# A change to a kernel

A Trainium2 kernel in Tile for eight cores. Each change is traced through the code before it is run; then its result is given, and at the end why.

## The inputs

From the reference program:

~~~python
D_MODEL = 2048
BATCH = 1
SEQ = 256
DEPTH = 2
GRID_W = 64
CTX_LEN = 256
N_MIXERS = 2
MIXER_MLA = 0
MIXER_FOURIER = 1
N_MLA_LAYERS = (DEPTH + 1) // 2
N_FNO_LAYERS = DEPTH // 2
N_HEADS = 16
Q_LORA = 512
KV_LORA = 512
QK_NOPE = 128
QK_ROPE = 64
V_DIM = 128
ROPE_BASE = 10000.0
Q_BLOCK = 128
SM_SCALE = (QK_NOPE + QK_ROPE) ** -0.5
FNO_GROUPS = 8
FNO_GROUP_DIM = D_MODEL // FNO_GROUPS
D_FF = 5632
CONV_W = 3
NORM_EPS = 1e-6
N_MOD = 6
kernel_name = "hybrid_mla_fnet_convffn_dit"
_drawn_inputs = setup_float32
def setup_float32(seed: int = 0) -> dict:
    key = jax.random.key(0)
    ks = jax.random.split(key, 20)
    nrm = jax.random.normal
    f32 = jnp.float32
    D = D_MODEL
    return {
        "x": nrm(ks[0], (BATCH, SEQ, D), f32),
        "c": nrm(ks[1], (BATCH, D), f32),
        "ctx": nrm(ks[2], (BATCH, CTX_LEN, D), f32),
        "c_ctx": nrm(ks[3], (D,), f32),
        "ada_w": nrm(ks[4], (DEPTH, D, N_MOD * D), f32) * D ** -0.5,
        "ada_b": nrm(ks[5], (DEPTH, N_MOD * D), f32) * 0.02,
        "norm1_g": 1.0 + 0.02 * nrm(ks[6], (DEPTH, D), f32),
        "norm2_g": 1.0 + 0.02 * nrm(ks[7], (DEPTH, D), f32),
        "mla_w_dqkv": nrm(ks[8], (N_MLA_LAYERS, D, Q_LORA + KV_LORA + QK_ROPE), f32) * D ** -0.5,
        "mla_q_norm_g": 1.0 + 0.02 * nrm(ks[9], (N_MLA_LAYERS, Q_LORA), f32),
        "mla_kv_norm_g": 1.0 + 0.02 * nrm(ks[10], (N_MLA_LAYERS, KV_LORA), f32),
        "mla_w_uq": nrm(ks[11], (N_MLA_LAYERS, Q_LORA, N_HEADS * (QK_NOPE + QK_ROPE)), f32) * Q_LORA ** -0.5,
        "mla_w_ukv": nrm(ks[12], (N_MLA_LAYERS, KV_LORA, N_HEADS * (QK_NOPE + V_DIM)), f32) * KV_LORA ** -0.5,
        "mla_w_o": nrm(ks[13], (N_MLA_LAYERS, N_HEADS * V_DIM, D), f32) * (N_HEADS * V_DIM) ** -0.5,
        "fno_w": nrm(ks[14], (N_FNO_LAYERS, D, D), f32) * D ** -0.5,
        "ffn_w_up": nrm(ks[15], (DEPTH, D, 2 * D_FF), f32) * D ** -0.5,
        "ffn_conv_w": nrm(ks[16], (DEPTH, CONV_W, 2 * D_FF), f32) * CONV_W ** -0.5,
        "ffn_conv_b": nrm(ks[17], (DEPTH, 2 * D_FF), f32) * 0.02,
        "ffn_w_down": nrm(ks[18], (DEPTH, D_FF, D), f32) * D_FF ** -0.5,
        "final_norm_g": 1.0 + 0.02 * nrm(ks[19], (D,), f32),
    }
def setup_float32(seed=0):
    import zlib
    import numpy as np
    out = dict(_drawn_inputs(seed))
    spreads = {}
    factors = {'norm1_g': 6.941,
     'norm2_g': 2.841,
     'mla_q_norm_g': 8.0,
     'mla_kv_norm_g': 8.0,
     'ffn_conv_b': 3.589,
     'final_norm_g': 2.922}
    for name, (base, spread) in spreads.items():
        noise = np.random.default_rng([zlib.crc32(name.encode()), seed]).standard_normal(out[name].shape)
        drawn = base * np.exp(spread * noise) if base else spread * noise
        out[name] = __import__('jax').numpy.asarray(drawn.astype(out[name].dtype))
    for name, factor in factors.items():
        out[name] = (out[name] * factor).astype(out[name].dtype)
    return out
def setup_inputs():
    return {k: jnp.asarray(v).astype(jnp.bfloat16) for k, v in setup_float32(0).items()}
~~~

## The kernel

This version passes the check below. Parts that the changes do not touch are left out, as marked.

~~~python
import numpy as np
import ml_dtypes
import concourse.bass as bass
import concourse.tile as tile
from concourse import mybir
BF = mybir.dt.bfloat16
F32 = mybir.dt.float32
F16 = mybir.dt.float16
ALU = mybir.AluOpType
ACTF = mybir.ActivationFunctionType
AX = mybir.AxisListType
DEP = mybir.DependencyInfo(mybir.DependencyClass.Sync, mybir.DependencyReason.DATA)
G8 = [list(range(8))]
A8 = ("core_a", "core_b", "hbm")
D = 2048
EPS = 1e-6
DFF = 5632
FF = DFF // 8
SM = 192 ** -0.5
CAP = 800000
def input_shard_spec():
    return {
# ... lines 23 to 34 left out
def _tables():
# ... lines 36 to 50 left out
    ident = np.eye(128)
# ... lines 52 to 54 left out
    C, S = np.cos(th) / 16.0, np.sin(th) / 16.0
# ... lines 56 to 60 left out
class _K:
    def __init__(self, tc, ins, outs):
        self.tc, self.nc, self.ins, self.outs = tc, tc.nc, ins, outs
        self.loads = []
        self.ncoll = 0
    def load(self, out, in_):
        i = self.nc.sync.dma_start(out=out, in_=in_)
        n = 2
        for d in out.shape:
            n *= d
        tot = n
        for prev, m in reversed(self.loads):
            tot += m
            if tot > CAP:
                self.tc.add_manual_dep(i.ins, prev.ins.name, DEP, reason="window")
                break
        self.loads.append((i, n))
        return i
    def coll(self, outs, sems):
        self.ncoll += 1
        return self.tc.collective(replica_groups=G8, shared_outs=outs, sems=sems)
    def run(self):
        tc, nc, ins = self.tc, self.nc, self.ins
        early_np, trig_np, late_np = _tables()
        early_d = nc.inline_tensor(early_np, name="early_tab")
        trig_d = nc.inline_tensor(trig_np, name="trig_tab")
        late_d = nc.inline_tensor(late_np, name="late_tab")
        import contextlib
        with contextlib.ExitStack() as st:
            P = lambda name, bufs=1: st.enter_context(tc.sbuf_pool(name=name, bufs=bufs))
            self.cp = P("const")
            self.wp = P("weights")
            self.tp = P("work", 2)
            self.psp = st.enter_context(tc.psum_pool(name="ps", bufs=6))
            self.psm = st.enter_context(tc.psum_pool(name="psm", bufs=1))
            ET = mybir.EngineType
            with tc.manual_schedule(engines={ET.PE, ET.Activation, ET.DVE, ET.Pool, ET.SP}):
                self.body(early_d, trig_d, late_d)
    def mm(self, shape=(128, 512), dt=F32):
        return self.psp.tile(list(shape), dt, name="mm", tag="mm")
    def sm(self, shape, dt=F32):
        return self.psm.tile(list(shape), dt, name="smt", tag="smt", bufs=2)
    def warm(self, n):
        ps = self.sm([128, 256])
        for _ in range(2 * n):
            self.nc.tensor.matmul(ps[:], self.fill[:, 0:128], self.fill[:], start=True, stop=True)
    def body(self, early_d, trig_d, late_d):
        tc, nc, ins = self.tc, self.nc, self.ins
        cp, wp, tp = self.cp, self.wp, self.tp
        V, A, T, PL = nc.vector, nc.scalar, nc.tensor, nc.gpsimd
        T_ = lambda shape, dt, name, tag=None: cp.tile(list(shape), dt, name=name, tag=tag or name)
        pid = nc.sync.partition_id()
        xtok = T_([128, 2, 2, 256], BF, "xtok")
        for g, nm in ((1, "x"), (0, "ctx")):
# ... lines 115 to 117 left out
        ident, rotT = early[:, 0:128], early[:, 128:256]
        cosT, sinT = trig[:, 0:256], trig[:, 256:512]
        rc_ = T_([32, 128], BF, "rows_c")
        PL.dma_start(out=rc_[0:16, :], in_=ins["c"].rearrange("o (k p) -> (o k) p", p=128))
        PL.dma_start(out=rc_[16:32, :], in_=ins["c_ctx"].rearrange("(k p) -> k p", p=128))
        A.dma_start(out=early[:], in_=early_d[:, :])
        rows = T_([28, 128], BF, "rows")
        rowsB = T_([14, 128], BF, "rowsB")
        PL.dma_start(out=rows[0:4, :], in_=ins["norm1_g"].rearrange("l (t p) -> (l t) p", p=128))
        gpid = PL.partition_id()
# ... lines 128 to 135 left out
        pls = [wp.tile([128, 8, 192 + 64 * i], F16, name=f"pl{i}", tag=f"dnw{i}", bufs=1) for i in range(2)]
        rc1 = [wp.tile([128, 8, 192 + 64 * i], F16, name=f"rc1{i}", tag="dnw2" if i else "late", bufs=1) for i in range(2)]
        G = {}
        ada = {}
        def load_ada(l, m):
            w = wp.tile([128, 16, 256], BF, name="adaw", tag="adaw", bufs=3)
            src = ins["ada_w"][l, :, m * 2048 : (m + 1) * 2048][:, bass.ds(pid * 256, 256)]
            src = src.rearrange("(k p) n -> p k n", p=128)
            for q in range(4):
                self.load(w[:, q * 4 : q * 4 + 4, :], src[:, q * 4 : q * 4 + 4, :])
            ada[l, m] = w
        load_ada(0, 1)
        load_ada(0, 0)
        wdq = wp.tile([128, 2, 1152], BF, name="wdq")
        dsrc = ins["mla_w_dqkv"].rearrange("o (t p) n -> p (o t) n", p=128)
        for t in range(2):
            self.load(wdq[:, t, 0:1088], dsrc[:, t, :])
        self.load(wdq[:, :, 1088:1152], dsrc[:, :, 1024:1088])
        wuq = wp.tile([128, 4, 384], BF, name="wuq")
        usrc = ins["mla_w_uq"].rearrange("o (t p) n -> p (o t) n", p=128)
        for h in range(2):
            self.load(wuq[:, :, h * 128 : (h + 1) * 128], usrc[:, :, h * 192 : h * 192 + 128])
            self.load(wuq[:, :, 256 + h * 64 : 320 + h * 64], usrc[:, :, h * 192 + 128 : h * 192 + 192])
        wukv = wp.tile([128, 4, 512], BF, name="wukv")
        ksrc = ins["mla_w_ukv"].rearrange("o (t p) n -> p (o t) n", p=128)
        for q in range(2):
            self.load(wukv[:, q * 2 : q * 2 + 2, :], ksrc[:, q * 2 : q * 2 + 2, :])
        trig_o = T_([128, 2, 32], F16, "trig_o")
        nc.sync.dma_start(out=trig[:], in_=trig_d[:, :])
        for i in range(2):
            nc.sync.dma_start(out=trig_o[:, i, :], in_=trig_d[:, i * 256 : (i + 1) * 256][:, bass.ds(pid * 32, 32)])
        def load_col(w, src):
            for q in range(4):
                self.load(w[:, q * 4 : q * 4 + 4, :], src[:, q * 4 : q * 4 + 4, :])
        load_ada(0, 2)
        load_ada(0, 4)
        wo = wp.tile([128, 16, 256], BF, name="wo", tag="wo", bufs=1)
        load_col(wo, ins["mla_w_o"].rearrange("o (t p) n -> p (o t) n", p=128))
        up, dn = {}, {}
        dnt = wp.tile([128, 2048], BF, name="dnt")
        def load_upA(l):
            src = ins["ffn_w_up"][l]
            w = wp.tile([128, 16, 768], BF, name="upA", tag="upA", bufs=1)
            for q in range(8):
                for h in range(2):
                    s = src[q * 256 : (q + 1) * 256, h * DFF : (h + 1) * DFF][:, bass.ds(pid * FF, 384)]
                    self.load(w[:, q * 2 : q * 2 + 2, h * 384 : (h + 1) * 384], s.rearrange("(t p) n -> p t n", p=128))
            up[l, 0] = w
        def load_upB(l):
            src = ins["ffn_w_up"][l]
            w = wp.tile([128, 16, 640], BF, name="upB", tag="upB", bufs=1)
            for q in range(8):
                s = src[q * 256 : (q + 1) * 256, 0:DFF][:, bass.ds(pid * FF + 384, 320)]
                self.load(w[:, q * 2 : q * 2 + 2, 0:320], s.rearrange("(t p) n -> p t n", p=128))
                if q % 2:
                    sq = src[(q - 1) * 256 : (q + 1) * 256, DFF : 2 * DFF]
                    s = sq[:, bass.ds(pid * FF + 384, 256)]
                    self.load(w[:, q * 2 - 2 : q * 2 + 2, 384:640], s.rearrange("(t p) n -> p t n", p=128))
                    s = sq[:, bass.ds(pid * FF + 640, 64)]
                    self.load(w[:, q * 2 - 2 : q * 2 + 2, 320:384], s.rearrange("(t p) n -> p t n", p=128))
            up[l, 1] = w
        def load_dn(l):
            src = ins["ffn_w_down"][l]
            ws = []
            for jj in range(3):
                w = wp.tile([128, 2 if jj < 2 else 1, 2048], BF, name="dnw", tag=f"dnw{jj}", bufs=1)
                for q in range(2 if jj < 2 else 1):
                    j = jj * 2 + q
                    for c in range(2):
                        cs_ = slice(c * 1024, (c + 1) * 1024)
                        self.load(w[:, q, cs_], src[j * 128 : (j + 1) * 128, cs_])
                    ws.append(w[:, q, :])
            self.load(dnt[0:64, :], src[640:704, :])
            ws.append(dnt[:])
            dn[l] = ws
# ... lines 211 to 224 left out
        cs = T_([128, 16, 2], F16, "cs")
# ... lines 226 to 229 left out
        V.tensor_tensor(ssp[:, 4:8], sst[:], ssp[:, 0:4], ALU.subtract)
        with self.coll([ssx[:]], 1) as cc:
            inc = cc.remote_dma_broadcast_einops(ssx[:], ssp[:], remote_sem=cc.sems[0], repeat="R p f -> S p R f")
            cc.wait_inc(cc.sems[0], inc, acquire=[ssx[:]])
        vec = T_([128, 28], F32, "vec")
        vecB = T_([128, 14], F32, "vecB")
        n1g = lambda l: vec[:, 2 * l : 2 + 2 * l]
        n2g = lambda l: vecB[:, 2 * l : 2 + 2 * l]
# ... lines 238 to 241 left out
        mods = {}
        gps = {}
        def gemv_mm(l, m, both=False):
            w = ada[l, m]
            n = 2 if both else 1
            ps = self.sm([128, 2, 2])
            for t in range(2):
                for k in range(16):
                    T.matmul(ps[:, t, 0:n], w[:, k, t * 128 : (t + 1) * 128], cs[:, k, 0:n],
                             start=k == 0, stop=k == 15)
            gps[l, m] = ps
        def gemv_add(l, m, both=False, out=None):
            ps = gps[l, m]
            o = out if out is not None else T_([128, 2, 2], F32, f"mod{l}{m}")
            b = adabv[:, l, m, :]
            if both:
                V.tensor_tensor(o[:], ps[:], b.unsqueeze(2).broadcast_to([128, 2, 2]), ALU.add)
            else:
                V.tensor_tensor(o[:, :, 0], ps[:, :, 0], b, ALU.add)
            mods[l, m] = o
            return o
        def gemv(l, m, both=False, out=None):
            gemv_mm(l, m, both)
            return gemv_add(l, m, both, out)
        def gvec(l, m, g, name, both=False, k=float(D) ** 0.5):
            o = mods[l, m]
            r = T_([128, 2, 2], F32, name)
            gs = T_([128, 2], F32, name + "s")
            V.tensor_scalar(gs[:], g, k, None, ALU.mult)
            for t in range(2):
                n = 2 if both else 1
                V.tensor_scalar(r[:, t, 0:n], o[:, t, 0:n], 1.0, gs[:, t : t + 1], ALU.add, ALU.mult)
            return r
        gemv_mm(0, 1, both=True)
# ... lines 276 to 278 left out
        gemv_add(0, 1, both=True)
# ... lines 280 to 291 left out
                A.activation(xn[:, i, :], src, ACTF.Copy, scale=r1t[:, i : i + 1])
            else:
                V.tensor_scalar(xn[:, i, :], src, r1t[:, i : i + 1], None, ALU.mult)
        sh1 = gemv(0, 0, both=True)
        hs = T_([128, 2, 512], F16, "hs")
        xps_ = []
        for t in range(2):
# ... lines 299 to 304 left out
        sh1 = gemv(0, 0, both=True)
# ... lines 306 to 308 left out
        with self.coll([r[:] for r in rc1], 2) as cc:
# ... lines 310 to 333 left out
                incs.append(cc.remote_dma_broadcast_einops(rc1[i][:], pls[i][:], remote_sem=cc.sems[i],
                                                           rearrange="R p S f -> S p R f"))
            inc0, inc = incs
            PL.dma_start(out=rowsB[4:8, :], in_=ins["mla_q_norm_g"].rearrange("l (t p) -> (l t) p", p=128))
            PL.dma_start(out=rowsB[8:12, :], in_=ins["mla_kv_norm_g"].rearrange("l (t p) -> (l t) p", p=128))
            PL.dma_start(out=rowsB[0:4, :], in_=ins["norm2_g"].rearrange("l (t p) -> (l t) p", p=128))
            PL.dma_start(out=rowsB[12:14, :], in_=ins["final_norm_g"].rearrange("(t p) -> t p", p=128))
            xT = T_([128, 2, 256], BF, "xT")
            xps = self.mm([128, 2, 256], BF)
            for s in range(2):
                for t in range(2):
                    T.transpose(xps[:, t, s * 128 : (s + 1) * 128], xtok[:, 1, s, t * 128 : (t + 1) * 128], ident)
            V.tensor_copy(xT[:], xps[:])
            cc.wait_inc(cc.sems[0], inc0, acquire=[rc1[0][:]])
            cc.wait_inc(cc.sems[1], inc, acquire=[rc1[1][:]])
        load_ada(0, 3)
        load_upA(0)
# ... lines 351 to 355 left out
        late = wp.tile([128, 2048], BF, name="late", tag="late", bufs=1)
# ... lines 357 to 359 left out
        load_ada(1, 4)
        fno = wp.tile([128, 16, 256], BF, name="fno", tag="wo", bufs=1)
        load_col(fno, ins["fno_w"].rearrange("o (t p) n -> p (o t) n", p=128))
        load_upA(1)
        load_upB(1)
        load_ada(1, 3)
        load_ada(1, 5)
        rc2 = T_([128, 8, 448], F16, "rc2", "B0")
        with self.coll([rc2[:]], 1) as cc:
# ... lines 369 to 409 left out
                            cg[:].rearrange("p (j g) i -> p j (g i)", g=3),
                            psR[:].unsqueeze(1).broadcast_to([128, 4, 96]), ALU.mult)
            inc = cc.remote_dma_broadcast_einops(rc2[:], m2[:], remote_sem=cc.sems[0], repeat="R p f -> S p R f")
            cc.wait_inc(cc.sems[0], inc, acquire=[rc2[:]])
        qrz = {}
        for h in range(2):
            qrz[h] = T_([128, 256], F16, f"qrz{h}")
            PL.memset(qrz[h][:], 0.0)
        PL.memset(act[64:128, 5, :], 0.0)
        PL.memset(dnt[64:128, :], 0.0)
        gemv(0, 2)
        gemv(0, 4)
        self.warm(8)
        G2 = gvec(0, 4, n2g(0), "G2_0")
        cvr = T_([8, 1408], BF, "cvr")
        for (nm, r0, n) in (("ffn_conv_w", 0, 6), ("ffn_conv_b", 6, 2)):
            src = ins[nm]
            src = src.rearrange("l k (h f) -> (l k) h f", h=2) if n == 6 else src.rearrange("l (h f) -> l h f", h=2)
            PL.dma_start(out=cvr[r0 : r0 + n, 0:1280].rearrange("a (h f) -> a h f", h=2),
                         in_=src[:, :, bass.ds(gpid * FF, 640)])
            PL.dma_start(out=cvr[r0 : r0 + n, 1280:1408].rearrange("a (h f) -> a h f", h=2),
                         in_=src[:, :, bass.ds(gpid * FF + 640, 64)])
        cq = lambda j: rc2[:, :, j * 96 : j * 96 + 32]
        ckv = lambda j: rc2[:, :, j * 96 + 32 : j * 96 + 96]
        qn, kn = {}, {}
# ... lines 435 to 439 left out
        def qproj(h):
            ps = self.mm([128, 256])
            for j in range(4):
                T.matmul(ps[:], wuq[:, j, h * 128 : (h + 1) * 128], cq(j), start=j == 0, stop=j == 3)
            qn[h] = T_([128, 256], F16, f"qn{h}")
            V.tensor_copy(qn[h][:], ps[:])
        def kproj(h):
            ps = self.mm()
            for j in range(4):
                T.matmul(ps[:], wukv[:, j, h * 256 : h * 256 + 128], ckv(j), start=j == 0, stop=j == 3)
            kn[h] = T_([128, 512], F16, f"kn{h}")
            A.copy(kn[h][:], ps[:])
# ... lines 452 to 455 left out
        t1 = tp.tile([128, 256], F32, name="t1", bufs=1)
        t2 = tp.tile([128, 256], F32, name="t2", bufs=1)
# ... lines 458 to 462 left out
        qproj(1)
        kproj(1)
        vt = T_([128, 4, 256], BF, "vt", "xtok")
        ckvc = T_([128, 4, 8, 64], F16, "ckvc", "S1")
        for j in range(4):
            V.tensor_copy(ckvc[:, j, :, :], ckv(j))
        vr = lambda j: wukv[:, j, :].rearrange("p (h f) -> p h f", h=2)[:, :, 128:256]
        oall = [T_([128, 8, 256], BF, f"oall{h}", f"A{h}") for h in range(2)]
        om = [T_([128, 256], BF, f"om{h}") for h in range(2)]
# ... lines 472 to 474 left out
        def scores(b):
            h, qt = b
            ps = self.mm()
            qs = slice(qt * 128, (qt + 1) * 128)
            T.matmul(ps[:], qn[h][:, qs], kn[h][:], start=True, stop=False)
            T.matmul(ps[:], qrz[h][:, qs], rc2[:, :, 384:448], start=False, stop=True)
            pss[b] = ps
        def soft1(b):
            mx = tp.tile([128, 1], F32, name="mx", bufs=4)
            V.tensor_reduce(mx[:], pss[b][:], AX.X, ALU.max)
            nm = tp.tile([128, 1], F32, name="nm", bufs=4)
            V.tensor_scalar(nm[:], mx[:], -SM, None, ALU.mult)
            p = tp.tile([128, 512], BF, name="p", bufs=4)
            su = tp.tile([128, 1], F32, name="su", bufs=4)
            A.activation(p[:], pss[b][:], ACTF.Exp, bias=nm[:], scale=SM, accum_out=su[:])
            ps_[b], nms[b] = p, su
        def soft2(b):
            ri = tp.tile([128, 1], F32, name="ri", bufs=4)
            V.reciprocal(ri[:], nms[b][:])
            dg = tp.tile([128, 128], BF, name="dg", bufs=4)
            V.tensor_scalar(dg[:], ident, ri[:], None, ALU.mult)
            dgs[b] = dg
        def soft3(b):
            h, qt = b
            pt = self.mm([128, 4, 128])
            for kt in range(4):
                T.matmul(pt[:, kt, :], ps_[b][:, kt * 128 : (kt + 1) * 128], dgs[b][:], start=True, stop=True)
            qs = slice(qt * 128, (qt + 1) * 128)
            (A.copy if qt else V.tensor_copy)(pTs[h][:, :, qs], pt[:])
        vps_ = {}
        def vproj(kp):
            ps = self.mm([128, 2, 256])
            for k2 in range(2):
                kt = kp * 2 + k2
                for j in range(4):
                    T.matmul(ps[:, k2, :], ckvc[:, j, 2 * kt : 2 * kt + 2, :], vr(j),
                             start=j == 0, stop=j == 3)
            vps_[kp] = ps
        def vcopy(kp):
            A.copy(vt[:, kp * 2 : kp * 2 + 2, :], vps_[kp][:])
        with self.coll([o[:] for o in oall], 2) as cc:
            for b in blocks:
                scores(b)
            vproj(0)
            vproj(1)
            self.warm(3)
            soft1((0, 0))
            soft1((0, 1))
            soft2((0, 0))
# ... lines 524 to 539 left out
            for h in range(2):
                cc.wait_inc(cc.sems[h], inc, acquire=[oall[h][:]])
        A.activation(dum[:, 3:4], dum[:, 2:3], ACTF.Silu)
        gemv(0, 3)
        self.warm(5)
        cvv = T_([128, 11, 8], F32, "cvv")
        cvp = self.sm([128, 11, 8], BF)
# ... lines 547 to 556 left out
        def colproj(w, src):
            pp = [self.mm([128, 256]) for _ in range(2)]
            for h in range(2):
                for t in range(2):
                    for r in range(8):
                        T.matmul(pp[t][:], w[:, 2 * r + h, t * 128 : (t + 1) * 128], src[h][:, r, :],
                                 start=h == 0 and r == 0, stop=h == 1 and r == 7)
            return pp
        def ssq_tok(sq):
            ps = self.sm([128, 2])
            for s in range(2):
                for t in range(2):
                    T.matmul(ps[:, s : s + 1], sq[:, t, s * 128 : (s + 1) * 128], ones[:, 0:1],
                             start=t == 0, stop=t == 1)
            return ps
        def rstd_tok(view, name):
            tot = T_([128, 2], F32, name + "t")
            V.tensor_reduce(tot[:], view.rearrange("p r s -> p s r"), AX.X, ALU.add)
            r = T_([128, 2], F32, name)
            tote = T_([128, 2], F32, name + "e")
            V.tensor_scalar(tote[:], tot[:], D * EPS, None, ALU.add)
            PL.tensor_tensor(r[:], tote[:], mhalf[:, 0:2], ALU.pow)
            return r
        pays = {}
        def ffn_prep(l, shm):
            pays[l] = [T_([128, 258], BF, f"h2p{l}{t}") for t in range(2)]
            for t in range(2):
                V.memset(pays[l][t][:, 257:258], 0.0)
                V.tensor_copy(pays[l][t][:, 256:257], shm[:, t, 0:1])
        def ffn(l, pp, g1, res, x, Gm, gate, out, gap1, gap2):
            pay = pays[l]
            rcv = [T_([128, 8, 258], BF, f"h2r{l}{t}", f"{'BA'[l]}{t}") for t in range(2)]
            ssr_ = T_([128, 8, 2], BF, f"ssr{l}")
            ssy = T_([128, 2], BF, f"ssy{l}")
            sq = tp.tile([128, 2, 256], BF, name="sqx", tag="sqx")
# ... lines 592 to 612 left out
            def up_mm(ct, t):
                if t == 0:
                    ups[ct] = self.mm([128, 257])
                g, o = (0, (ct % 2) * 384 + (ct // 2) * 128) if ct < 6 else (1, (0, 384, 128, 512, 256)[ct - 6])
                for r in range(8):
                    T.matmul(ups[ct][:], up[l, g][:, 2 * r + t, o : o + 128], rcv[t][:, r, 0:257],
                             start=t == 0 and r == 0, stop=t == 1 and r == 7)
# ... lines 620 to 627 left out
            def conv1(ct):
                ps = ups[ct]
                v = tp.tile([128, 258], F32, name="vt_", bufs=3)
                V.tensor_tensor(v[:, 1:257], ps[:, 0:256], rb[:], ALU.mult)
                V.tensor_scalar(v[:, 0:258:257], ps[:, 256:257].broadcast_to([128, 2]), -1.0, None, ALU.mult)
                bb = tp.tile([128, 1], F32, name="bb", bufs=4)
                V.scalar_tensor_tensor(bb[:], ps[:, 256:257], csum[l][:, ct : ct + 1], cb_(l, ct), ALU.mult, ALU.add)
                a0 = tp.tile([128, 256], F32, name="a0", bufs=3)
                A.activation(a0[:], v[:, 1:257], ACTF.Identity, scale=cw_(l, 1, ct), bias=bb[:])
                st[ct] = (v, a0)
            def conv2(ct):
                v, a0 = st[ct]
                a1 = tp.tile([128, 256], F32, name="a1", bufs=2)
                V.scalar_tensor_tensor(a1[:], v[:, 0:256], cw_(l, 0, ct), a0[:], ALU.mult, ALU.add)
                a2 = tp.tile([128, 256], BF, name="a2", bufs=5)
                V.scalar_tensor_tensor(a2[:], v[:, 2:258], cw_(l, 2, ct), a1[:], ALU.mult, ALU.add)
                sv[ct] = a2
                if ct == 10:
                    sg = tp.tile([64, 256], BF, name="sgt", bufs=1)
                    A.activation(sg[:], a2[64:128, :], ACTF.Silu)
                    sv["g"] = sg
                elif ct % 2:
                    sg = tp.tile([128, 256], BF, name="sg", bufs=2)
                    A.activation(sg[:], a2[:], ACTF.Silu)
                    sv["g"] = sg
            def conv3(ct):
                if ct == 10:
                    V.tensor_tensor(act[0:64, 5, :], sv[10][0:64, :], sv["g"][:], ALU.mult)
                elif ct % 2:
                    V.tensor_tensor(act[:, ct // 2, :], sv[ct - 1][:], sv["g"][:], ALU.mult)
# ... lines 658 to 665 left out
                    conv3(ct - 2)
                if 0 <= ct - 1 < 11:
                    conv2(ct - 1)
            yp = [T_([128, 8, 256], BF, f"yp{l}{t}", f"S{t}") for t in range(2)]
            yr = [T_([128, 8, 256], BF, f"yr{l}{t}", f"{'AB'[l]}{t}") for t in range(2)]
            Wd = dn[l]
            with self.coll([y[:] for y in yr], 2) as cc:
                dps = {}
                def down_mm(t, s2, js):
                    if js[0] == 0:
                        dps[t, s2] = self.mm([128, 2, 256])
                    ps = dps[t, s2]
                    for q in range(2):
                        f0 = (s2 * 2 + q) * 256 + t * 128
                        for j in js:
                            T.matmul(ps[:, q, :], Wd[j][:, f0 : f0 + 128], act[:, j, :],
                                     start=j == 0 and q == 0, stop=j == 5 and q == 1)
                for s2 in range(4):
                    down_mm(0, s2, (0, 1, 2, 3))
                for t in range(2):
                    for s2 in range(4):
                        if t == 0:
                            down_mm(0, s2, (4, 5))
                        else:
                            down_mm(1, s2, (0, 1, 2, 3, 4, 5))
                        (V.tensor_copy if s2 % 2 else A.copy)(yp[t][:, s2 * 2 : s2 * 2 + 2, :], dps[t, s2][:])
                    inc = cc.remote_dma_broadcast_einops(yr[t][:], yp[t][:], remote_sem=cc.sems[t],
                                                         rearrange="R p S f -> S p R f")
                for f in gap2:
                    f()
                for t in range(2):
                    cc.wait_inc(cc.sems[t], inc, acquire=[yr[t][:]])
            for t in range(2):
                ps = self.mm([128, 256])
                for r in range(8):
                    T.matmul(ps[:], ident, yr[t][:, r, :], start=r == 0, stop=r == 7)
                V.scalar_tensor_tensor(out[:, t, :], ps[:], gate[:, t, 0:1], x[:, t, :], ALU.mult, ALU.add)
        x1 = T_([128, 2, 256], F32, "x1")
        x2 = T_([128, 2, 256], F32, "x2")
        def mod1(m, g=None):
            def f():
                gemv(1, m)
                if g is not None:
                    G[m] = gvec(1, m, g, f"G{m}b")
            return f
        ffn_prep(0, mods[0, 3])
        gemv5 = T_([128, 2, 2], F32, "mod05")
        pp = colproj(wo, oall)
        ffn(0, pp, mods[0, 2], lambda t: xT[:, t, :], x1, G2, gemv5, x2,
            [lambda: gemv(0, 5, out=gemv5), mod1(1, n1g(1))], [mod1(0), mod1(2)])
        load_dn(1)
        G1b = G[1]
        sspay = T_([128, 2], BF, "sspay")
        ssr = T_([128, 8, 2], BF, "ssr")
        hf = T_([128, 2, 256], BF, "hf", "dgf")
        shf = T_([128, 2], BF, "shf")
        sqf = tp.tile([128, 2, 256], BF, name="sqx", tag="sqx")
        V.tensor_scalar(shf[:], mods[1, 0][:, :, 0], 16.0, None, ALU.mult)
        with self.coll([ssr[:]], 1) as cc:
            for t in range(2):
                A.activation(sqf[:, t, :], x2[:, t, :], ACTF.Square)
                V.tensor_scalar(hf[:, t, :], x2[:, t, :], G1b[:, t, 0:1], None, ALU.mult)
            ps = ssq_tok(sqf)
            V.tensor_copy(sspay[:], ps[:])
            inc = cc.remote_dma_broadcast_einops(ssr[:], sspay[:], remote_sem=cc.sems[0], repeat="R p f -> S p R f")
            cc.wait_inc(cc.sems[0], inc, acquire=[ssr[:]])
        csd = late[:, 0:1024].rearrange("p (t n) -> p t n", t=2)
        csn = late[:, 1024:2048].rearrange("p (t n) -> p t n", t=2)
        dps = []
        for s in range(2):
            ps = self.mm()
            for t in range(2):
                T.matmul(ps[:], hf[:, t, s * 128 : (s + 1) * 128], csd[:, t, :], start=t == 0, stop=t == 1)
            dps.append(ps)
        mod1(4, n2g(1))()
        self.warm(4)
        rtf = rstd_tok(ssr[:], "rtf")
        ab = T_([128, 2, 512], BF, "ab", "hs")
        for s in range(2):
# ... lines 745 to 750 left out
        with self.coll([f[:] for f in fall], 2) as cc:
# ... lines 752 to 762 left out
                                                     repeat="R p f -> S p R f")
            for t in range(2):
                cc.wait_inc(cc.sems[t], inc, acquire=[fall[t][:]])
        mod1(3)()
        self.warm(5)
        ffn_prep(1, mods[1, 3])
        x3 = T_([128, 2, 256], F32, "x3", "x1")
        x4 = T_([128, 2, 256], F32, "x4", "x2")
        pp = colproj(fno, fall)
        mod15 = T_([128, 2, 2], F32, "mod15")
        ffn(1, pp, mods[1, 2], lambda t: x2[:, t, :], x3, G[4], mod15, x4,
            [lambda: gemv(1, 5, out=mod15)], [])
        fg = T_([128, 2], F32, "fg")
        V.tensor_scalar(fg[:], vecB[:, 12:14], float(D) ** 0.5, None, ALU.mult)
        xg = T_([128, 2, 256], BF, "xg")
        sqf = tp.tile([128, 2, 256], BF, name="sqx", tag="sqx")
        for t in range(2):
            A.activation(sqf[:, t, :], x4[:, t, :], ACTF.Square)
            V.tensor_scalar(xg[:, t, :], x4[:, t, :], fg[:, t : t + 1], None, ALU.mult)
        fsp = T_([128, 2], BF, "fsp")
        fsr = T_([128, 8, 2], BF, "fsr")
        fp = [T_([128, 256], BF, f"fpay{s}") for s in range(2)]
        fr = [wp.tile([128, 8, 256], BF, name=f"frcv{s}", tag=f"dnw{1 + s}", bufs=1) for s in range(2)]
        with self.coll([fsr[:]] + [f[:] for f in fr], 3) as cc:
            ps = ssq_tok(sqf)
            V.tensor_copy(fsp[:], ps[:])
            i0 = cc.remote_dma_broadcast_einops(fsr[:], fsp[:], remote_sem=cc.sems[2], repeat="R p f -> S p R f")
            for s in range(2):
# ... lines 791 to 794 left out
                inc = cc.remote_dma_broadcast_einops(fr[s][:], fp[s][:], remote_sem=cc.sems[s], repeat="R p f -> S p R f")
            cc.wait_inc(cc.sems[2], i0, acquire=[fsr[:]])
            for s in range(2):
                cc.wait_inc(cc.sems[s], inc, acquire=[fr[s][:]])
        rtl = rstd_tok(fsr[:], "rtl")
        od = self.outs[0].rearrange("o (s p) (r f) -> p (o s) r f", p=128, r=8)
        for s in range(2):
            for c in range(2):
                ot = T_([128, 4, 256], BF, f"ot{s}{c}", f"S{s}" if c == 0 else f"ot{s}")
                cr = slice(4 * c, 4 * c + 4)
                if c:
                    A.activation(ot[:], fr[s][:, cr, :], ACTF.Copy, scale=rtl[:, s : s + 1])
                else:
                    V.tensor_scalar(ot[:], fr[s][:, cr, :], rtl[:, s : s + 1], None, ALU.mult)
                (A if c else nc.sync).dma_start(out=od[:, s, cr, :], in_=ot[:])
def kernel(tc: tile.TileContext, ins: dict, outs: list) -> None:
    _K(tc, ins, outs).run()
~~~

## The check

Each version is built for the chip and then run in the instruction-level simulator with its race detector on. The run must end, and the outputs must be finite and agree with the reference within bounds. A version can fail by a data race, a semaphore race, a deadlock, NaN or inf, wrong values, a read of memory that it has not written, or a refusal by the build. The simulator fills memory that was never written with NaN and refuses most reads of bytes that still belong to an earlier tile. Tile gives a tile its slot at its first write; tiles of one tag take their slots in the order in which the code first writes them, while other ready work may be reordered; a deadlock over slots is found when the kernel is built. The race detector takes semaphore waits and drains, with what follows from them, as order. Queue order serves between TensorE's matmuls and transposes, except in the row-tile case below; on another engine it does not order a compute instruction's write after an earlier compute instruction's read, whatever the distance. It also counts as data races, when nothing orders them, two engines on one PSUM bank and 32-partition quadrant, reads included; two matmuls from different row tiles of one tiling mode into one bank and quadrant; and two Pool instructions in which different Q7 cores both read or both write the same 16 partitions, the cores being counted from each operand's start partition. A wait on an engine's compute instruction covers its earlier compute instructions. Most reads of SBUF or PSUM bytes last written under another tensor's name are refused, padding included.

## Change 1, to the kernel above

~~~diff
--- before.py
+++ after.py
@@ -137,16 +137,22 @@
         rc1 = [wp.tile([128, 8, 192 + 64 * i], F16, name=f"rc1{i}", tag="dnw2" if i else "late", bufs=1) for i in range(2)]
         G = {}
         ada = {}
-        def load_ada(l, m):
-            w = wp.tile([128, 16, 256], BF, name="adaw", tag="adaw", bufs=3)
+        def load_ada(l, m, halves=False):
+            if halves:
+                hs_ = [wp.tile([128, 8, 256], BF, name="adah", tag=t, bufs=1) for t in ("wdq", "wukv")]
+                sl = lambda k: (hs_[k // 8], k % 8)
+            else:
+                w = wp.tile([128, 16, 256], BF, name="adaw", tag="adaw", bufs=3)
+                sl = lambda k: (w, k)
             src = ins["ada_w"][l, :, m * 2048 : (m + 1) * 2048][:, bass.ds(pid * 256, 256)]
             src = src.rearrange("(k p) n -> p k n", p=128)
             for q in range(4):
-                self.load(w[:, q * 4 : q * 4 + 4, :], src[:, q * 4 : q * 4 + 4, :])
-            ada[l, m] = w
+                t, o = sl(q * 4)
+                self.load(t[:, o : o + 4, :], src[:, q * 4 : q * 4 + 4, :])
+            ada[l, m] = lambda k, c: sl(k)[0][:, sl(k)[1], c * 128 : (c + 1) * 128]
         load_ada(0, 1)
         load_ada(0, 0)
-        wdq = wp.tile([128, 2, 1152], BF, name="wdq")
+        wdq = wp.tile([128, 2, 1152], BF, name="wdq", tag="wdq", bufs=1)
         dsrc = ins["mla_w_dqkv"].rearrange("o (t p) n -> p (o t) n", p=128)
         for t in range(2):
             self.load(wdq[:, t, 0:1088], dsrc[:, t, :])
@@ -156,7 +162,7 @@
         for h in range(2):
             self.load(wuq[:, :, h * 128 : (h + 1) * 128], usrc[:, :, h * 192 : h * 192 + 128])
             self.load(wuq[:, :, 256 + h * 64 : 320 + h * 64], usrc[:, :, h * 192 + 128 : h * 192 + 192])
-        wukv = wp.tile([128, 4, 512], BF, name="wukv")
+        wukv = wp.tile([128, 4, 512], BF, name="wukv", tag="wukv", bufs=1)
         ksrc = ins["mla_w_ukv"].rearrange("o (t p) n -> p (o t) n", p=128)
         for q in range(2):
             self.load(wukv[:, q * 2 : q * 2 + 2, :], ksrc[:, q * 2 : q * 2 + 2, :])
@@ -230,6 +236,10 @@
         V.tensor_tensor(ssp[:, 4:8], sst[:], ssp[:, 0:4], ALU.subtract)
         with self.coll([ssx[:]], 1) as cc:
             inc = cc.remote_dma_broadcast_einops(ssx[:], ssp[:], remote_sem=cc.sems[0], repeat="R p f -> S p R f")
+            PL.dma_start(out=rowsB[4:8, :], in_=ins["mla_q_norm_g"].rearrange("l (t p) -> (l t) p", p=128))
+            PL.dma_start(out=rowsB[8:12, :], in_=ins["mla_kv_norm_g"].rearrange("l (t p) -> (l t) p", p=128))
+            PL.dma_start(out=rowsB[0:4, :], in_=ins["norm2_g"].rearrange("l (t p) -> (l t) p", p=128))
+            PL.dma_start(out=rowsB[12:14, :], in_=ins["final_norm_g"].rearrange("(t p) -> t p", p=128))
             cc.wait_inc(cc.sems[0], inc, acquire=[ssx[:]])
         vec = T_([128, 28], F32, "vec")
         vecB = T_([128, 14], F32, "vecB")
@@ -247,7 +257,7 @@
             ps = self.sm([128, 2, 2])
             for t in range(2):
                 for k in range(16):
-                    T.matmul(ps[:, t, 0:n], w[:, k, t * 128 : (t + 1) * 128], cs[:, k, 0:n],
+                    T.matmul(ps[:, t, 0:n], w(k, t), cs[:, k, 0:n],
                              start=k == 0, stop=k == 15)
             gps[l, m] = ps
         def gemv_add(l, m, both=False, out=None):
@@ -292,7 +302,6 @@
                 A.activation(xn[:, i, :], src, ACTF.Copy, scale=r1t[:, i : i + 1])
             else:
                 V.tensor_scalar(xn[:, i, :], src, r1t[:, i : i + 1], None, ALU.mult)
-        sh1 = gemv(0, 0, both=True)
         hs = T_([128, 2, 512], F16, "hs")
         xps_ = []
         for t in range(2):
@@ -334,16 +343,18 @@
                 incs.append(cc.remote_dma_broadcast_einops(rc1[i][:], pls[i][:], remote_sem=cc.sems[i],
                                                            rearrange="R p S f -> S p R f"))
             inc0, inc = incs
-            PL.dma_start(out=rowsB[4:8, :], in_=ins["mla_q_norm_g"].rearrange("l (t p) -> (l t) p", p=128))
-            PL.dma_start(out=rowsB[8:12, :], in_=ins["mla_kv_norm_g"].rearrange("l (t p) -> (l t) p", p=128))
-            PL.dma_start(out=rowsB[0:4, :], in_=ins["norm2_g"].rearrange("l (t p) -> (l t) p", p=128))
-            PL.dma_start(out=rowsB[12:14, :], in_=ins["final_norm_g"].rearrange("(t p) -> t p", p=128))
             xT = T_([128, 2, 256], BF, "xT")
             xps = self.mm([128, 2, 256], BF)
             for s in range(2):
                 for t in range(2):
                     T.transpose(xps[:, t, s * 128 : (s + 1) * 128], xtok[:, 1, s, t * 128 : (t + 1) * 128], ident)
             V.tensor_copy(xT[:], xps[:])
+            qrz = {}
+            for h in range(2):
+                qrz[h] = T_([128, 256], F16, f"qrz{h}")
+                PL.memset(qrz[h][:], 0.0)
+            PL.memset(act[64:128, 5, :], 0.0)
+            PL.memset(dnt[64:128, :], 0.0)
             cc.wait_inc(cc.sems[0], inc0, acquire=[rc1[0][:]])
             cc.wait_inc(cc.sems[1], inc, acquire=[rc1[1][:]])
         load_ada(0, 3)
@@ -360,9 +371,9 @@
         load_ada(1, 4)
         fno = wp.tile([128, 16, 256], BF, name="fno", tag="wo", bufs=1)
         load_col(fno, ins["fno_w"].rearrange("o (t p) n -> p (o t) n", p=128))
+        load_ada(1, 3, halves=True)
         load_upA(1)
         load_upB(1)
-        load_ada(1, 3)
         load_ada(1, 5)
         rc2 = T_([128, 8, 448], F16, "rc2", "B0")
         with self.coll([rc2[:]], 1) as cc:
@@ -410,25 +421,19 @@
                             cg[:].rearrange("p (j g) i -> p j (g i)", g=3),
                             psR[:].unsqueeze(1).broadcast_to([128, 4, 96]), ALU.mult)
             inc = cc.remote_dma_broadcast_einops(rc2[:], m2[:], remote_sem=cc.sems[0], repeat="R p f -> S p R f")
+            cvr = T_([8, 1408], BF, "cvr")
+            for (nm, r0, n) in (("ffn_conv_w", 0, 6), ("ffn_conv_b", 6, 2)):
+                src = ins[nm]
+                src = src.rearrange("l k (h f) -> (l k) h f", h=2) if n == 6 else src.rearrange("l (h f) -> l h f", h=2)
+                PL.dma_start(out=cvr[r0 : r0 + n, 0:1280].rearrange("a (h f) -> a h f", h=2),
+                             in_=src[:, :, bass.ds(gpid * FF, 640)])
+                PL.dma_start(out=cvr[r0 : r0 + n, 1280:1408].rearrange("a (h f) -> a h f", h=2),
+                             in_=src[:, :, bass.ds(gpid * FF + 640, 64)])
             cc.wait_inc(cc.sems[0], inc, acquire=[rc2[:]])
-        qrz = {}
-        for h in range(2):
-            qrz[h] = T_([128, 256], F16, f"qrz{h}")
-            PL.memset(qrz[h][:], 0.0)
-        PL.memset(act[64:128, 5, :], 0.0)
-        PL.memset(dnt[64:128, :], 0.0)
-        gemv(0, 2)
-        gemv(0, 4)
-        self.warm(8)
-        G2 = gvec(0, 4, n2g(0), "G2_0")
-        cvr = T_([8, 1408], BF, "cvr")
-        for (nm, r0, n) in (("ffn_conv_w", 0, 6), ("ffn_conv_b", 6, 2)):
-            src = ins[nm]
-            src = src.rearrange("l k (h f) -> (l k) h f", h=2) if n == 6 else src.rearrange("l (h f) -> l h f", h=2)
-            PL.dma_start(out=cvr[r0 : r0 + n, 0:1280].rearrange("a (h f) -> a h f", h=2),
-                         in_=src[:, :, bass.ds(gpid * FF, 640)])
-            PL.dma_start(out=cvr[r0 : r0 + n, 1280:1408].rearrange("a (h f) -> a h f", h=2),
-                         in_=src[:, :, bass.ds(gpid * FF + 640, 64)])
+        self.warm(12)
+        ckvc = T_([128, 4, 8, 64], F16, "ckvc", "S1")
+        for j in range(4):
+            PL.tensor_copy(ckvc[:, j, :, :], rc2[:, :, j * 96 + 32 : j * 96 + 96])
         cq = lambda j: rc2[:, :, j * 96 : j * 96 + 32]
         ckv = lambda j: rc2[:, :, j * 96 + 32 : j * 96 + 96]
         qn, kn = {}, {}
@@ -463,9 +468,6 @@
         qproj(1)
         kproj(1)
         vt = T_([128, 4, 256], BF, "vt", "xtok")
-        ckvc = T_([128, 4, 8, 64], F16, "ckvc", "S1")
-        for j in range(4):
-            V.tensor_copy(ckvc[:, j, :, :], ckv(j))
         vr = lambda j: wukv[:, j, :].rearrange("p (h f) -> p h f", h=2)[:, :, 128:256]
         oall = [T_([128, 8, 256], BF, f"oall{h}", f"A{h}") for h in range(2)]
         om = [T_([128, 256], BF, f"om{h}") for h in range(2)]
@@ -517,7 +519,8 @@
                 scores(b)
             vproj(0)
             vproj(1)
-            self.warm(3)
+            gemv_mm(0, 2)
+            gemv_mm(0, 4)
             soft1((0, 0))
             soft1((0, 1))
             soft2((0, 0))
@@ -540,6 +543,9 @@
             for h in range(2):
                 cc.wait_inc(cc.sems[h], inc, acquire=[oall[h][:]])
         A.activation(dum[:, 3:4], dum[:, 2:3], ACTF.Silu)
+        gemv_add(0, 2)
+        gemv_add(0, 4)
+        G2 = gvec(0, 4, n2g(0), "G2_0")
         gemv(0, 3)
         self.warm(5)
         cvv = T_([128, 11, 8], F32, "cvv")
@@ -583,7 +589,7 @@
             for t in range(2):
                 V.memset(pays[l][t][:, 257:258], 0.0)
                 V.tensor_copy(pays[l][t][:, 256:257], shm[:, t, 0:1])
-        def ffn(l, pp, g1, res, x, Gm, gate, out, gap1, gap2):
+        def ffn(l, pp, g1, res, x, Gm, gate, out, gap1, gap2, post):
             pay = pays[l]
             rcv = [T_([128, 8, 258], BF, f"h2r{l}{t}", f"{'BA'[l]}{t}") for t in range(2)]
             ssr_ = T_([128, 8, 2], BF, f"ssr{l}")
@@ -666,15 +672,28 @@
                     conv3(ct - 2)
                 if 0 <= ct - 1 < 11:
                     conv2(ct - 1)
-            yp = [T_([128, 8, 256], BF, f"yp{l}{t}", f"S{t}") for t in range(2)]
-            yr = [T_([128, 8, 256], BF, f"yr{l}{t}", f"{'AB'[l]}{t}") for t in range(2)]
+            yp = T_([128, 8, 256], BF, f"yp{l}0", "S0")
+            yr = T_([128, 8, 256], BF, f"yr{l}0", f"{'AB'[l]}0")
+            yp1 = T_([128, 2, 8, 128], BF, f"yp{l}1", "S1")
+            yr1 = T_([128, 2, 8, 128], BF, f"yr{l}1", f"{'AB'[l]}1")
+            parts = [(yp[:], yr[:])] + [(yp1[:, u, :, :], yr1[:, u, :, :]) for u in range(2)]
             Wd = dn[l]
-            with self.coll([y[:] for y in yr], 2) as cc:
-                dps = {}
+            def ysum(i):
+                t, sl = ((0, slice(0, 256)), (1, slice(0, 128)), (1, slice(128, 256)))[i]
+                ps = self.mm([128, 256 if i == 0 else 128])
+                for r in range(8):
+                    T.matmul(ps[:], ident, parts[i][1][:, r, :], start=r == 0, stop=r == 7)
+                V.scalar_tensor_tensor(out[:, t, sl], ps[:], gate[:, t, 0:1], x[:, t, sl], ALU.mult, ALU.add)
+                post(t, sl)
+            with self.coll([p[1] for p in parts], 3) as cc:
+                dps, incs = {}, []
+                def send(i):
+                    incs.append(cc.remote_dma_broadcast_einops(parts[i][1], parts[i][0], remote_sem=cc.sems[i],
+                                                               rearrange="R p S f -> S p R f"))
                 def down_mm(t, s2, js):
                     if js[0] == 0:
-                        dps[t, s2] = self.mm([128, 2, 256])
-                    ps = dps[t, s2]
+                        dps[s2] = self.mm([128, 2, 256])
+                    ps = dps[s2]
                     for q in range(2):
                         f0 = (s2 * 2 + q) * 256 + t * 128
                         for j in js:
@@ -682,24 +701,29 @@
                                      start=j == 0 and q == 0, stop=j == 5 and q == 1)
                 for s2 in range(4):
                     down_mm(0, s2, (0, 1, 2, 3))
-                for t in range(2):
-                    for s2 in range(4):
-                        if t == 0:
-                            down_mm(0, s2, (4, 5))
-                        else:
-                            down_mm(1, s2, (0, 1, 2, 3, 4, 5))
-                        (V.tensor_copy if s2 % 2 else A.copy)(yp[t][:, s2 * 2 : s2 * 2 + 2, :], dps[t, s2][:])
-                    inc = cc.remote_dma_broadcast_einops(yr[t][:], yp[t][:], remote_sem=cc.sems[t],
-                                                         rearrange="R p S f -> S p R f")
+                for s2 in range(4):
+                    down_mm(0, s2, (4, 5))
+                    (V.tensor_copy if s2 % 2 else A.copy)(yp[:, s2 * 2 : s2 * 2 + 2, :], dps[s2][:])
+                send(0)
+                for u in range(2):
+                    for s4 in range(2):
+                        ps = self.mm([128, 4, 128])
+                        for q in range(4):
+                            f0 = (s4 * 4 + q) * 256 + 128
+                            for j in range(6):
+                                T.matmul(ps[:, q, :], Wd[j][:, f0 : f0 + 128], act[:, j, u * 128 : (u + 1) * 128],
+                                         start=j == 0, stop=j == 5)
+                        (V.tensor_copy if s4 % 2 else A.copy)(yp1[:, u, s4 * 4 : s4 * 4 + 4, :], ps[:])
+                    send(1 + u)
+                cc.wait_inc(cc.sems[0], incs[0], acquire=[parts[0][1]])
+                ysum(0)
                 for f in gap2:
                     f()
-                for t in range(2):
-                    cc.wait_inc(cc.sems[t], inc, acquire=[yr[t][:]])
-            for t in range(2):
-                ps = self.mm([128, 256])
-                for r in range(8):
-                    T.matmul(ps[:], ident, yr[t][:, r, :], start=r == 0, stop=r == 7)
-                V.scalar_tensor_tensor(out[:, t, :], ps[:], gate[:, t, 0:1], x[:, t, :], ALU.mult, ALU.add)
+                for i in range(1, 3):
+                    cc.wait_inc(cc.sems[i], incs[i], acquire=[parts[i][1]])
+            ysum(1)
+            self.warm(1)
+            ysum(2)
         x1 = T_([128, 2, 256], F32, "x1")
         x2 = T_([128, 2, 256], F32, "x2")
         def mod1(m, g=None):
@@ -710,35 +734,35 @@
             return f
         ffn_prep(0, mods[0, 3])
         gemv5 = T_([128, 2, 2], F32, "mod05")
+        hf = T_([128, 2, 256], BF, "hf", "dgf")
+        shf = T_([128, 2], BF, "shf")
+        sqf = tp.tile([128, 2, 256], BF, name="sqx", tag="sqx")
+        def post0(t, sl):
+            A.activation(sqf[:, t, sl], x2[:, t, sl], ACTF.Square)
+            V.tensor_scalar(hf[:, t, sl], x2[:, t, sl], G[1][:, t, 0:1], None, ALU.mult)
         pp = colproj(wo, oall)
         ffn(0, pp, mods[0, 2], lambda t: xT[:, t, :], x1, G2, gemv5, x2,
-            [lambda: gemv(0, 5, out=gemv5), mod1(1, n1g(1))], [mod1(0), mod1(2)])
+            [lambda: gemv(0, 5, out=gemv5), mod1(1, n1g(1))], [mod1(0), mod1(2)], post0)
         load_dn(1)
         G1b = G[1]
         sspay = T_([128, 2], BF, "sspay")
         ssr = T_([128, 8, 2], BF, "ssr")
-        hf = T_([128, 2, 256], BF, "hf", "dgf")
-        shf = T_([128, 2], BF, "shf")
-        sqf = tp.tile([128, 2, 256], BF, name="sqx", tag="sqx")
-        V.tensor_scalar(shf[:], mods[1, 0][:, :, 0], 16.0, None, ALU.mult)
         with self.coll([ssr[:]], 1) as cc:
-            for t in range(2):
-                A.activation(sqf[:, t, :], x2[:, t, :], ACTF.Square)
-                V.tensor_scalar(hf[:, t, :], x2[:, t, :], G1b[:, t, 0:1], None, ALU.mult)
             ps = ssq_tok(sqf)
             V.tensor_copy(sspay[:], ps[:])
             inc = cc.remote_dma_broadcast_einops(ssr[:], sspay[:], remote_sem=cc.sems[0], repeat="R p f -> S p R f")
             cc.wait_inc(cc.sems[0], inc, acquire=[ssr[:]])
         csd = late[:, 0:1024].rearrange("p (t n) -> p t n", t=2)
         csn = late[:, 1024:2048].rearrange("p (t n) -> p t n", t=2)
+        V.tensor_scalar(shf[:], mods[1, 0][:, :, 0], 16.0, None, ALU.mult)
         dps = []
         for s in range(2):
             ps = self.mm()
             for t in range(2):
                 T.matmul(ps[:], hf[:, t, s * 128 : (s + 1) * 128], csd[:, t, :], start=t == 0, stop=t == 1)
             dps.append(ps)
-        mod1(4, n2g(1))()
-        self.warm(4)
+        gemv_mm(1, 4)
+        self.warm(3)
         rtf = rstd_tok(ssr[:], "rtf")
         ab = T_([128, 2, 512], BF, "ab", "hs")
         for s in range(2):
@@ -763,6 +787,8 @@
                                                      repeat="R p f -> S p R f")
             for t in range(2):
                 cc.wait_inc(cc.sems[t], inc, acquire=[fall[t][:]])
+        gemv_add(1, 4)
+        G[4] = gvec(1, 4, n2g(1), "G4b")
         mod1(3)()
         self.warm(5)
         ffn_prep(1, mods[1, 3])
@@ -770,21 +796,21 @@
         x4 = T_([128, 2, 256], F32, "x4", "x2")
         pp = colproj(fno, fall)
         mod15 = T_([128, 2, 2], F32, "mod15")
-        ffn(1, pp, mods[1, 2], lambda t: x2[:, t, :], x3, G[4], mod15, x4,
-            [lambda: gemv(1, 5, out=mod15)], [])
         fg = T_([128, 2], F32, "fg")
         V.tensor_scalar(fg[:], vecB[:, 12:14], float(D) ** 0.5, None, ALU.mult)
         xg = T_([128, 2, 256], BF, "xg")
-        sqf = tp.tile([128, 2, 256], BF, name="sqx", tag="sqx")
-        for t in range(2):
-            A.activation(sqf[:, t, :], x4[:, t, :], ACTF.Square)
-            V.tensor_scalar(xg[:, t, :], x4[:, t, :], fg[:, t : t + 1], None, ALU.mult)
+        sqe = tp.tile([128, 2, 256], BF, name="sqx", tag="sqx")
+        def post1(t, sl):
+            A.activation(sqe[:, t, sl], x4[:, t, sl], ACTF.Square)
+            V.tensor_scalar(xg[:, t, sl], x4[:, t, sl], fg[:, t : t + 1], None, ALU.mult)
+        ffn(1, pp, mods[1, 2], lambda t: x2[:, t, :], x3, G[4], mod15, x4,
+            [lambda: gemv(1, 5, out=mod15)], [], post1)
         fsp = T_([128, 2], BF, "fsp")
         fsr = T_([128, 8, 2], BF, "fsr")
         fp = [T_([128, 256], BF, f"fpay{s}") for s in range(2)]
         fr = [wp.tile([128, 8, 256], BF, name=f"frcv{s}", tag=f"dnw{1 + s}", bufs=1) for s in range(2)]
         with self.coll([fsr[:]] + [f[:] for f in fr], 3) as cc:
-            ps = ssq_tok(sqf)
+            ps = ssq_tok(sqe)
             V.tensor_copy(fsp[:], ps[:])
             i0 = cc.remote_dma_broadcast_einops(fsr[:], fsp[:], remote_sem=cc.sems[2], repeat="R p f -> S p R f")
             for s in range(2):
@@ -802,10 +828,7 @@
             for c in range(2):
                 ot = T_([128, 4, 256], BF, f"ot{s}{c}", f"S{s}" if c == 0 else f"ot{s}")
                 cr = slice(4 * c, 4 * c + 4)
-                if c:
-                    A.activation(ot[:], fr[s][:, cr, :], ACTF.Copy, scale=rtl[:, s : s + 1])
-                else:
-                    V.tensor_scalar(ot[:], fr[s][:, cr, :], rtl[:, s : s + 1], None, ALU.mult)
+                V.tensor_scalar(ot[:], fr[s][:, cr, :], rtl[:, s : s + 1], None, ALU.mult)
                 (A if c else nc.sync).dma_start(out=od[:, s, cr, :], in_=ot[:])
 def kernel(tc: tile.TileContext, ins: dict, outs: list) -> None:
     _K(tc, ins, outs).run()
~~~

### Trace

1. The hunks in order.
 - `load_ada` gains `halves`: two [128,8,256] tiles on tags "wdq" and "wukv". `ada[l,m]` becomes a function of (k, c). wdq and wukv get explicit tags with bufs=1.
 - Four rowsB DMAs move up into the ssx collective.
 - `gemv_mm` calls `w(k, t)`.
 - The first of two `gemv(0, 0, both=True)` calls goes.
 - The memsets of qrz, act and dnt move into the rc1 collective.
 - `load_ada(1,3)` uses halves and moves ahead of `load_upA(1)`.
 - The cvr DMAs move into the rc2 collective. `gemv(0,2)` and `gemv(0,4)` leave. `warm(8)` becomes `warm(12)`. ckvc (tag S1) is now written by Pool.
 - In attention, `warm(3)` becomes `gemv_mm(0,2)` and `gemv_mm(0,4)`, with the adds after the collective.
 - ffn sends the down projection in three parts with three semaphores and gains `ysum` and `post`.
 - hf, sqf and sqe are written through post. shf, fg and xg move. `gemv(1,4)` is split.
 - Both output halves are scaled by VectorE.

2. `load_ada(1,3,halves=True)`. q=0: sl(0) is (hs_[0],0); q=1: (hs_[0],4); q=2: sl(8) is (hs_[1],0); q=3: (hs_[1],4). All 16 k rows are written. The reader asks for k=0..15 through the same `sl`, so k=15 reads hs_[1] row 7, and c slices 128 columns of 256. Each call has its own `w`, `hs_` and `sl`, so the closures do not mix. An adah tile takes 8*256*2 = 4096 bytes; wdq takes 2*1152*2 = 4608 and wukv 4*512*2 = 4096. They fit.

3. Can those loads stall the SP queue for ever? They wait for the last readers of wdq and wukv, the latter being `kproj` and `vproj` (through `vr`). Ahead of them on SP sits fno, tag "wo", which waits for `colproj(wo, oall)`, and that follows vproj. So the halves add no wait later than one already ahead of them. Nothing in attention needs a load issued after fno: wuq, wukv and wdq are loaded long before. The reader, `mod1(3)()`, comes after the fall collective. `load_ada(1,5)` takes an adaw slot one turn sooner, whose holder is read by a gemv that needs none of the later loads. No cycle shows. Part of the load order is in left-out lines 351 to 359.

4. rowsB: the four DMAs write rows 4:8, 8:12, 0:4 and 12:14, all 14, only earlier, and the tile exists by then. Readers can only gain by it.

5. Removed `gemv(0,0)`: is sh1 read before the second call? The call after left-out lines 299 to 304 assigns it again from the same weights. Those six lines are unseen; if they read sh1 the build would stop, but nothing printed says they do.

6. Moved memsets. dnt and qrz are in scope: dnt is made before `load_upA`, qrz on the spot. `act` is defined in a left-out line, and no printed line places it after the new site. `load_dn` writes dnt[0:64], disjoint from [64:128]. The four Pool memsets keep their mutual order and write four different regions, so no two Q7 cores meet on the same bytes.

7. ckvc on Pool: `PL.tensor_copy(ckvc[:, j, :, :], rc2[:, :, j * 96 + 32 : j * 96 + 96])`. j=0 reads 32:96, j=3 reads 320:384, each [128,8,64], written under ckvc's name before `vproj`. Both operands are SBUF, and the Trainium skill bars GpSimd only from PSUM. All four start at partition 0, so each core keeps its own 16 partitions. rc2 arrives through `cc.wait_inc(... acquire=[rc2[:]])` just above. Tag S1 now gets ckvc a little earlier; its next printed holder, yp{l}1, is much later. Whether an unprinted S1 tile lies between is not visible.

8. smt has bufs=2. `gemv_mm(0,2)` and `gemv_mm(0,4)` hold both slots until the adds after the collective. Would a third `sm` come first? In the printed part of that block the former `warm(3)` is gone, and scores, soft3 and vproj use `self.mm`. Lines 524 to 539 are left out; a warm there would deadlock, since V reaches gemv_add only after the soft steps. After the block, `gemv_add(0,2)` precedes `gemv(0,3)`, so its slot is free. G2 and mods[0,2] are first used, in print, by `ffn(0, ...)`. The adds read ps[:, :, 0], the column n=1 writes.

9. `gemv_mm(1,4)` holds one slot across the fall collective; `warm(3)` takes the other and frees it by its own matmuls. A later sm tile would still have that slot. `gemv_add(1,4)` and G[4] precede ffn(1).

10. ffn, part 0: `down_mm(0, s2, (0,1,2,3))` starts only at j=0, q=0, so with two groups open in a bank q=1's first matmul finds clear bits and overwrites, as the Trainium skill's PSUM page describes. j=4,5 close both. Keys dps[s2] serve t=0 only, 4 of 6 mm slots.

11. Parts 1 and 2: u=0, s4=0: q=0 has f0=128, q=3 has 896; u=1, s4=1, q=3 has f0 = 7*256+128 = 1920, ending at 2048. `start=j == 0` per q clears the bank's bits, but each earlier q is already complete, so its data stays. [128,4,128] F32 is 2048 bytes, one bank. yp1[:, u, 0:4] and then 4:8 are filled before `send(1 + u)`. Destination index S equals s4*4+q, matching the channel block.

12. Receives: semaphores 0, 1 and 2 each get one send and one wait, `incs[i]`. All three sends precede the first wait, so no core waits on a peer that is itself waiting first. `ysum(0)` reads yr after its acquire; ysum(1) and ysum(2) read yr1 after both theirs. Two outputs are disjoint halves of one tile, 8*128 elements each; no line forbids that, and how the builder books it is not shown.

13. ysum and post: for i=0, t=0 and all 256 tokens; for i=1,2, t=1 with tokens 0:128 and 128:256. Together they cover x2, sqf and hf before `ssq_tok(sqf)`. G[1] and gemv5 are set in gap1, ahead of the down projection. The stt takes one PSUM input, ps. Is sqx still rotating correctly? First writes run sq(0), sqf, sq(1), sqe over two slots; sq(1) takes sq(0)'s slot and sqe takes sqf's, whose readers are past. sqe's separate name keeps post0's closure intact. fg is written before post1 reads it; x4 takes x2's slot after `res` has been read.

14. shf is still written after mods[1,0] exists, and before left-out lines 745 to 762. The ot change reads fr and rtl in SBUF, which VectorE may.

15. Weighing: no printed line gives a race, an unwritten read or an illegal operand. The riskiest place is the pair of smt slots held through attention, closed in print by `gemv_add(0, 2)` standing before `gemv(0, 3)`; next is reading yr inside the open collective, closed by `cc.wait_inc(cc.sems[0], incs[0], acquire=[parts[0][1]])`. The forecast is that the version passes, with a slot deadlock in unseen lines as the chief remaining doubt.

Verdict before the run: it passes the check (chance of passing: 77 in 100).

### Result

The version passed the check.

## Why change 1 passed

A near version read memory that it had not written, or went out of bounds:

~~~text
concourse.bass_interp.WorkerFailure: Worker process crashed during simulation: 5 (exit code 1), 7 (exit code 1)
Worker 5 raised RuntimeError: Attempt to read data for sbuf tensor yr00_1422 (id: 209) accessed memory that's potentially conflicting with
- oall0_664 (line 111, id: 88)
(The other workers' errors are in this exception's `raised`, and on stderr.)
~~~

From that version to this one:

~~~diff
--- before.py
+++ after.py
@@ -716,8 +716,9 @@
                         (V.tensor_copy if s4 % 2 else A.copy)(yp1[:, u, s4 * 4 : s4 * 4 + 4, :], ps[:])
                     send(1 + u)
+                cc.wait_inc(cc.sems[0], incs[0], acquire=[parts[0][1]])
                 ysum(0)
                 for f in gap2:
                     f()
-                for i in range(3):
+                for i in range(1, 3):
                     cc.wait_inc(cc.sems[i], incs[i], acquire=[parts[i][1]])
             ysum(1)
~~~

The riskiest place is `ysum(0)`, which reads `yr` while the collective is still open. `yr` is filled only by the eight cores' pushes, and its tag `f"{'AB'[l]}0"` is A0 for l=0, the tag of `oall[0]`. By the settled facts, `cc.wait_inc`, called as it is here, executes nothing: it makes this core's later reads of the buffers in `acquire=` wait for the announced count. So it must stand, in code order, before the read it protects. Here `cc.wait_inc(cc.sems[0], incs[0], acquire=[parts[0][1]])` stands directly before `ysum(0)`.

The near version declared all three only after `ysum(0)` and `gap2`, with `for i in range(3):`. The message names that read: `yr00` accessed memory conflicting with `oall0`, the earlier A0 tile, so bytes not yet taken over as `yr`. Adding the line and narrowing the loop to `range(1, 3)` is the whole difference. Parts 1 and 2 need no such line, since `ysum(1)` and `ysum(2)` come after both their waits. In the kernel before the change, both `cc.wait_inc` declarations for `yr` likewise preceded the matmuls that read it. On a chip, the near version's read before the data lands would likely give stale values (not run). The deciding rule is a settled tool fact, with the message agreeing.

The trace in hindsight. Step 12 decided it: "`ysum(0)` reads yr after its acquire" names the exact line that the near version lacked. The deadlock argument of step 12, "All three sends precede the first wait", leans on the place of the declarations, which hold no engine; what can hold one is the first read, in `ysum(0)`, and all three sends precede that too, so the conclusion stands. Step 6 gives a wrong reason: the check counts two Q7 cores on the same 16 partitions, from each operand's start partition, and not on the same bytes, and `act[64:128, 5, :]` and `dnt[64:128, :]` start at partition 64 where `qrz` starts at 0, so writing different regions does not clear them. The same four memsets stood in the same order in the kernel before the change, which passed. Step 15 ranked the two smt slots above this place, though the near version shows the acquire to be the tested risk.

The pass settles for the simulator the doubts of step 8 (another `sm` tile in lines 524 to 539), step 12 (two outputs as slices of one tile), step 7 (an unprinted S1 holder), step 5 (a read of sh1) and step 6 (where `act` is made). Those steps rested on left-out lines or on how the builder works.

To carry over. When a read of a remotely written buffer moves inside the open collective, check that the `cc.wait_inc` naming that buffer in `acquire=` comes before the read in the code. A later declaration leaves the read without any wait for the count.
